# A change to a kernel

A Trainium2 kernel in raw Bass. Each change is traced through the code before it is run; then its result is given, and at the end why.

## The inputs

From the reference program:

~~~python
D_MODEL = 1024
BATCH = 1
SEQ = 1024
DEPTH = 1
DEC_BATCH = 1
DEC_SEQ = 256
PAST_LEN = 128
D_MIX = D_MODEL
HY_WIDTH = D_MIX // 2
HY_STREAMS = 3
SHORT_CONV = 3
FILT_BANDS = 16
FILT_EMB = 1 + 2 * FILT_BANDS
FILT_HIDDEN = 64
DECAY_TARGET = 1e-2
FAST_DECAY_PCT = 0.3
SLOW_DECAY_PCT = 1.5
N_HEADS = 8
QK_NOPE = 64
QK_ROPE = 32
QK_DIM = QK_NOPE + QK_ROPE
V_DIM = 64
MLA_WIDTH = N_HEADS * V_DIM
Q_LORA = 256
KV_LORA = 128
ROPE_THETA = 10000.0
Q_BLOCK = 128
D_FF = 4 * D_MODEL
PLE_DIM = 256
EPS = 1e-6
IN_COLS = HY_STREAMS * HY_WIDTH + Q_LORA + KV_LORA + QK_ROPE
kernel_name = "hymba_hyena_mla_encoder"
F32 = jnp.float32
~~~

The reference program's inputs, by name, type and shape:

~~~text
x_prompt: float32 [1, 1024, 1024]
x_sample: float32 [1, 256, 1024]
p_prompt: float32 [1, 1, 1024, 256]
p_sample: float32 [1, 1, 256, 256]
attn_norm_w: float32 [1, 1024]
w_in: float32 [1, 1024, 1952]
conv_w: float32 [1, 3, 1536]
conv_b: float32 [1, 1536]
filt_w1: float32 [1, 33, 64]
filt_b1: float32 [1, 64]
filt_freq: float32 [1, 64]
filt_w2: float32 [1, 64, 64]
filt_b2: float32 [1, 64]
filt_w3: float32 [1, 64, 1024]
filt_bias: float32 [1, 512]
q_a_norm_w: float32 [1, 256]
w_q_b: float32 [1, 256, 768]
kv_a_norm_w: float32 [1, 128]
w_kv_b: float32 [1, 128, 1024]
q_norm_w: float32 [1, 96]
k_norm_w: float32 [1, 96]
hy_out_norm_w: float32 [1, 512]
mla_out_norm_w: float32 [1, 512]
w_out: float32 [1, 1024, 1024]
mlp_norm_w: float32 [1, 1024]
w_mlp1: float32 [1, 1024, 4096]
w_mlp2: float32 [1, 4096, 1024]
w_ple_gate: float32 [1, 1024, 1024]
w_ple_proj: float32 [1, 256, 1024]
ple_norm_w: float32 [1, 1024]
~~~

## The kernel

This version passes the check below. Parts that the changes do not touch are left out, as marked.

~~~python
import math
from contextlib import ExitStack
import numpy as np
import concourse.bass as bass
from concourse import mybir
F32 = mybir.dt.float32
F32R = mybir.dt.float32r
ALU = mybir.AluOpType
ACT = mybir.ActivationFunctionType
AX = mybir.AxisListType
P = 128
D = 1024
LP, LS = 1024, 256
T = LP + LS
KD = D // P
HW = 512
CT = HW // P
NH, ROPE, QK = 8, 32, 96
EPS = 1e-6
BANK = 512
TOKENS = [(0, 512), (512, 512), (1024, 256)]
TZ = T + 1
SEG = [(0, 0, LP), (LP + 1, LP, LS)]
B_IN = 0
B_ATT = B_IN + 16
B_OUT = B_ATT + 9
# ... lines 27 to 29 left out
B_END = B_GATE + 8
J_IN = 0
# ... lines 32 to 38 stand in the diff
ADDED = [[1, 2] + [2 * m + 1 for m in range(2, 8)], [3, 4] + [2 * m + 2 for m in range(2, 8)]]
J_MLP = J_D + 21
# ... lines 41 to 56 left out
class Steps:
    def __init__(self, eng, sem):
        self.eng, self.sem, self.start, self.count = eng, sem, 0, 0
    def did(self, ins):
        ins.then_inc(self.sem, 1)
        self.count += 1
    def settle(self, but=0):
        self.eng.wait_ge(self.sem, self.start + self.count - but)
    def link(self, ins):
        self.did(ins)
        self.settle()
    def enter(self, i, per):
        self.before, self.per = self.start + self.count, per
        self.start, self.count = i * per + self.before, 0
    def leave(self, times):
        assert self.count == self.per, (self.count, self.per)
        self.start, self.count = self.before + times * self.per, 0
def build(nc, A, OUT):
    with ExitStack() as ctx:
        def sem(name):
            return ctx.enter_context(nc.semaphore(name))
        SLAB = 212448
        ctx.enter_context(nc.sbuf_tensor("slab", [P, SLAB // 4], F32))
        BASE = 16512
        def at(name, cols, offset, dt=F32, parts=P):
            assert offset % 32 == 0 and offset + 4 * cols <= SLAB - 32, (name, offset + 4 * cols)
            return nc.alloc_sbuf_tensor_at(name, [parts, cols], dt, offset=BASE + offset)
        TB, GB = 4 * T, 4 * BANK
        PRM, LSUM, NMAX, CON, RING = 0, 384, 704, 736, 1760
        R1 = RING + 6 * 4096
        R2 = R1 + 16 * TB
        ZB = -(-CT * 4 * TZ // 32) * 32
        R3 = R2 + 2 * ZB
        R4 = R3 + 4 * TB
        prm = at("prm", NPARAM, PRM)
# ... lines 92 to 97 stand in the diff
        ones, ident = con[:, 0:P], con[:, P:2 * P]
        wst = [at(f"wst{s}", 1024, RING + 4096 * s) for s in range(2)]
        wh = [at(f"wh{s}", 1024, RING + 4096 * (2 + s), F32R) for s in range(2)]
        wl = [at(f"wl{s}", 1024, RING + 4096 * (4 + s), F32R) for s in range(2)]
# ... lines 102 to 106 left out
        def par(name, k=0):
            return prm[:, PCOL[name] + k:PCOL[name] + k + 1]
# ... lines 109 to 127 left out
        zc = at("zc", CT * TZ, R2 + ZB)
# ... lines 129 to 145 left out
        om = x0c
        kroped, krsq, tabq = [at(n, T, R3 + k * TB) for k, n in enumerate(["kroped", "krsq", "tabq"])]
        con2 = at("con2", 560, R3 + 3 * TB)
        selq = con2[:, 0:1]
        selk = [con2[:, 8 * k:8 * k + 8] for k in range(1, 6)]
        spread = [con2[0:NH, 48 + P * k:48 + P * (k + 1)] for k in range(4)]
# ... lines 152 to 157 stand in the diff
        ql = [at(f"ql{s}", T, R1 + (8 + s) * TB, F32R) for s in range(2)]
        kh = [at(f"kh{s}", T, R1 + (10 + s) * TB, F32R) for s in range(2)]
        kl = [at(f"kl{s}", T, R1 + (12 + s) * TB, F32R) for s in range(2)]
        vs = at("vs", 10 * 256, R1 + 14 * TB, F32R)
        ex = [at(f"ex{s}", LP, R4 + 4096 * s) for s in range(2)]
        pth = [at(f"pth{s}", 8 * 256, R4 + 8192 + 8192 * s, F32R) for s in range(2)]
        ptl = [at(f"ptl{s}", 8 * 256, R4 + 24576 + 8192 * s, F32R) for s in range(2)]
        csq0, csq1, cf0, cf1, cf2, cf3 = [at(n, T, R4 + 8192 + k * TB) for k, n in
                                          enumerate(["csq0", "csq1", "cf0", "cf1", "cf2", "cf3"])]
        csq, cf, ksq = [csq0, csq1], [cf0, cf1, cf2, cf3], [csq0, csq1, cf0, cf1]
# ... lines 168 to 173 stand in the diff
        xhl = at("xhl", 8 * T, R2, F32R)
        xh = [tok(xhl, k) for k in range(4)] + [tok(XH, k) for k in range(4)]
# ... lines 176 to 182 left out
        ps = ctx.enter_context(nc.psum_tensor("ps", [P, 8 * BANK], F32))
        def acc(j):
            s = j % 2 * 3 * BANK
            return ps[:, s:s + T]
        def bank(k, n=BANK):
            return ps[:, k * BANK:k * BANK + n]
        def sub(t, k):
            return t[:, k * P:(k + 1) * P]
        prm_in, filt_in, decay_in = sem("prm_in"), sem("filt_in"), sem("decay_in")
        w_in0, w_in1 = sem("w_in0"), sem("w_in1")
        w_loaded = [w_in0, w_in1]
        w_hi, w_lo = sem("w_hi"), sem("w_lo")
        mm_done, acc_free = sem("mm_done"), sem("acc_free")
        dve_step = sem("dve_step")
        filt_mm, filt_arg, filt_sin, y_ready = sem("filt_mm"), sem("filt_arg"), sem("filt_sin"), sem("y_ready")
        kern_ev = sem("kern_ev")
        y_hi, y_lo, spec_mm, spec_free = sem("y_hi"), sem("y_lo"), sem("spec_mm"), sem("spec_free")
        table_in = [sem(f"table_in{k}") for k in range(4)]
        table_hi, table_lo = sem("table_hi"), sem("table_lo")
        kst_out0, kst_out1, kf_in0, kf_in1 = sem("kst_out0"), sem("kst_out1"), sem("kf_in0"), sem("kf_in1")
        kst_out, kf_in = [kst_out0, kst_out1], [kf_in0, kf_in1]
        x_in = [sem(f"x_in{k}") for k in range(KD)]
        x_sq, x_sum, x_hi, x_lo = sem("x_sq"), sem("x_sum"), sem("x_hi"), sem("x_lo")
        z_ready, zt_mm, zt_ev, hy_done = sem("z_ready"), sem("zt_mm"), sem("zt_ev"), sem("hy_done")
# ... lines 207 to 213 stand in the diff
        s_mm, s_max, s_exp, t_mm, t_hi, t_lo, pv_mm, o_cp, o_ev = [
            sem(n) for n in ("s_mm", "s_max", "s_exp", "t_mm", "t_hi", "t_lo", "pv_mm", "o_cp", "o_ev")]
        linv_ready, pst_in = sem("linv_ready"), sem("pst_in")
        xr_in = [sem(f"xr_in{k}") for k in range(KD)]
        ss_ready = sem("ss_ready")
        n_sq, n_sum, n_rt, n_hi, n_lo = [sem(n) for n in ("n_sq", "n_sum", "n_rt", "n_hi", "n_lo")]
# ... lines 220 to 230 stand in the diff
                sp.dma_start(wst[slot][:, :], A["wb"][bass.ds(b, 1)].rearrange("a p c -> p (a c)")
                             ).then_inc(w_loaded[slot], 16)
# ... lines 233 to 238 stand in the diff
                sp.dma_start(stage[g % 4], A["tab"][g][:, 0:BANK]).then_inc(table_in[g % 4], 16)
            sp.dma_start(feat[:, :], A["feat"]).then_inc(filt_in, 16)
# ... lines 241 to 265 left out
            sp.wait_ge(w_lo, 16)
            for n, (g, inverse) in enumerate(TABLES):
# ... lines 268 to 271 left out
                if not inverse:
                    if g >= 2:
# ... lines 274 to 289 stand in the diff
                sp.dma_start(tok(X, k), tok(A["xT"], k)).then_inc(xr_in[k], 16)
            with sp.Fori(0, 35) as i:
# ... lines 292 to 306 left out
        def _(act):
            fn = nc.scalar.activation
            def split(b, free=None, landed=None):
                act.wait_ge(w_loaded[b % 2], 16 * (b // 2 + 1) if landed is None else landed)
                if free is not None:
                    act.wait_ge(*free)
                fn(wh[b % 2][:, :], wst[b % 2][:, :], ACT.Copy).then_inc(w_hi, 1)
            def split_in(i, per, b, free):
                split(b, free, i * (8 * per) + 16 * (b // 2 + 1))
            def roots(job, n, done, cols=10, col=0, slot=None):
# ... lines 317 to 322 stand in the diff
            for layer in range(2):
                act.wait_ge(filt_arg, layer + 1)
                fn(fhid[:, :], farg[:, :], ACT.Sin).then_inc(filt_sin, 1)
            def spectrum_out(g):
# ... lines 327 to 329 left out
                fn(kst[g % 2][:, :], ps[:, g % 2 * 1024:g % 2 * 1024 + 1024], ACT.Copy).then_inc(spec_free, 1)
# ... lines 331 to 399 left out
            for g in range(8, 12):
                if g < GROUPS:
                    p_part(g, g % 2)
# ... lines 403 to 410 stand in the diff
            def key_squares(pair):
                act.wait_ge(mm_done, J_K + pair + 1)
# ... lines 413 to 419 stand in the diff
            fn(kroped[96:128, :], kroped[64:96, :], ACT.Copy).then_inc(kr_u, 1)
            act.wait_ge(mm_done, J_K + 5)
# ... lines 422 to 477 stand in the diff
                for c, o, n in SEG:
                    q = k % CT * TZ + c
                    ins = fn(XH[:, k * T + o:k * T + o + n], src[:, q:q + n], ACT.Identity, scale=w)
                ins.then_inc(n_hi, 1)
            def mixer_square(k, dst):
                for c, o, n in SEG:
                    q = k % CT * TZ + c
                    ins = fn(dst[:, o:o + n], (zc if k < CT else om)[:, q:q + n], ACT.Square)
                ins.then_inc(n_sq, 1)
# ... lines 487 to 498 stand in the diff
            side_root(0, HW)
            for k in range(CT):
                act.wait_ge(acc_free, SPREAD[k] + 1)
# ... lines 502 to 579 left out
            for m in range(KD):
# ... lines 581 to 589 left out
                fn(dsq[:, :], acc(j), ACT.Sigmoid).then_inc(acc_free, 1)
# ... lines 591 to 593 left out
        def _(pool):
            G = nc.gpsimd
            def lo_part(k, src, n):
                th, tl = tables[k]
                pool.wait_ge(table_hi, n)
                G.tensor_tensor(tl, src, th.bitcast(F32), ALU.subtract).then_inc(table_lo, 1)
            for g in range(GROUPS):
                lo_part(g % 4, stage[g % 4], g + 1)
# ... lines 602 to 607 stand in the diff
            st = Steps(dve, dve_step)
# ... lines 609 to 614 stand in the diff
                st.link(V.reciprocal(rinv[:, col:col + 10], root[:, col:col + 10]))
# ... lines 616 to 618 left out
            def tell(s):
                st.settle()
                dve.sem_inc(s, 1)
            def tt(o, a, b, op):
                st.did(V.tensor_tensor(o, a, b, op))
            def axpy(o, c, a, b, op=ALU.add):
                st.did(V.scalar_tensor_tensor(o, a, c, b, ALU.mult, op))
            def scale(o, a, c):
                st.did(V.tensor_scalar(o, a, c, None, ALU.mult))
# ... lines 628 to 634 left out
            for layer in range(2):
                bias, freq = par("filt_b1" if layer == 0 else "filt_b2"), par("filt_freq")
# ... lines 637 to 864 left out
            for g in range(8, GROUPS):
                product(g, g % 2, 80)
                dve.wait_ge(p_lo, g - 1)
# ... lines 868 to 874 stand in the diff
            I_ = lambda r: w[5 + 2 * (r - 1)]
            yt = zT[:, :].rearrange("p (c t) -> p c t", c=CT)
# ... lines 877 to 963 left out
            def gated(k):
                for c, o, n in SEG:
                    q = slice(k * TZ + c, k * TZ + c + n)
                    axpy(zc[:, q], par("filt_bias", k), zc[:, q], yt[:, k, o:o + n])
                st.settle()
# ... lines 969 to 976 stand in the diff
            def keys(pair):
# ... lines 978 to 986 left out
            V.tensor_tensor(krsq[:, :], tok(lat, 3), tok(lat, 3), ALU.mult).then_inc(kr_t, 1)
            dve.wait_ge(tab_in, 32)
            V.scalar_tensor_tensor(crot[:, :], tok(lat, 3), par("kr_norm"), ctab[:, :], ALU.mult, ALU.mult
# ... lines 990 to 996 stand in the diff
            dve.wait_ge(kr_u, 1)
            V.tensor_tensor(kroped[64:96, :], crot[64:96, :], cshift[64:96, :], ALU.add).then_inc(kr_s, 1)
            dve.wait_ge(kr_u, 2)
            dve.wait_ge(k_rt, 1)
# ... lines 1001 to 1082 stand in the diff
                src, w = (zc, par("hy_norm", k)) if k < CT else (om, par("mla_norm", k - CT))
                dve.wait_ge(n_hi, k + 1)
                for c, o, n in SEG:
                    q = k % CT * TZ + c
                    ins = V.scalar_tensor_tensor(XL[:, k * T + o:k * T + o + n], src[:, q:q + n], w,
# ... lines 1088 to 1249 left out
        def _(pe):
            mm = nc.tensor.matmul
            def passes(out, terms, first=True, last=True):
                n = len(terms)
                for k, ((ah, al), (bh, bl)) in enumerate(terms):
                    mm(out, ah, bh, start=first and k == 0, stop=False)
                    mm(out, ah, bl, start=False, stop=False)
                    ins = mm(out, al, bh, start=False, stop=last and k == n - 1)
                return ins
            def weights_ready(b):
                pe.wait_ge(w_lo, b + 1)
            def slot_ready(j):
                if not (isinstance(j, int) and j < 2):
                    pe.wait_ge(acc_free, j - 1)
            def linear(j, jslot, slot, subs, xs, waits=(), first=True, last=True, aside={}):
                if first:
                    slot_ready(j)
                for k, (s, (xh, xl)) in enumerate(zip(subs, xs)):
                    if waits:
                        pe.wait_ge(*waits[k])
                    for a, b in ((wh, xh), (wh, xl), (wl, xh)):
                        for o, n in TOKENS:
                            ins = mm(acc(jslot)[:, o:o + n], sub(a[slot], s), b[:, o:o + n],
                                     start=(first and k == 0 and a is wh and b is xh),
                                     stop=(last and k == len(subs) - 1 and a is wl))
                    if last and k == len(subs) - 1:
                        ins.then_inc(mm_done, 1)
                    for step in aside.get(k, ()):
                        step()
            def sums(j, jslot, squares, col=0, vec=None):
                for t in range(10):
                    ins = mm(acc(jslot)[:, col + t:col + t + 1], sub(squares, t), ones[:, 0:1] if vec is None else vec,
                             start=True, stop=True)
                return ins
# ... lines 1284 to 1379 left out
            lx = [(tok(LH, k), tok(LL, k)) for k in range(3)]
# ... lines 1381 to 1387 left out
            for o, n in TOKENS:
                for k, t in enumerate(ksq + [krsq]):
                    ins = mm(acc(J_K + 4)[0:NH, o:o + n], selk[k], t[:, o:o + n], start=(k == 0), stop=(k == 4))
# ... lines 1391 to 1470 stand in the diff
                ins = nc.tensor.transpose(acc(J_D)[0:NH, t * P:(t + 1) * P], lsum[:, t * NH:(t + 1) * NH], ident)
            ins.then_inc(mm_done, 1)
# ... lines 1473 to 1621 left out
    wb = np.zeros((B_END, 8, P, P), np.float32)
# ... lines 1623 to 1625 left out
    cols = [w_in[:, a:b] for a, b in order] + [np.concatenate([both, both], 1)]
    for c in range(CT):
        for part in (1, 2, 0):
# ... lines 1629 to 1636 left out
        wb[B_ATT, p] = kv[:, :, 0:64].reshape(P, P)
# ... lines 1638 to 1672 left out
def kernel(**inputs):
# ... lines 1674 to 1678 left out
    tabq, tabk = rotary_tables()
# ... lines 1680 to 1689 left out
    }
# ... lines 1691 to 1696 stand in the diff
    y = run_bass_kernel_spmd(nc, [arrays], core_ids=[0]).results[0]["yT"]
    y = np.asarray(y).reshape(P, KD, T).transpose(2, 1, 0).reshape(T, D)
    return np.ascontiguousarray(y[:LP])[None], np.ascontiguousarray(y[LP:])[None]
~~~

## The check

Each version is built for the chip and then run in the instruction-level simulator with its race detector on. The run must end, and the outputs must be finite and agree with the reference within bounds. A version can fail by a data race, a semaphore race, a deadlock, NaN or inf, wrong values, a read of memory that it has not written, or a refusal by the build. The simulator fills memory that was never written with NaN and refuses most reads of bytes that still belong to an earlier tile.

## Change 1, to the kernel above

~~~diff
--- before.py
+++ after.py
@@ -32,7 +32,7 @@
 J_LAT = J_IN + 18
 J_K = J_LAT + 3
 J_ATT = J_K + 5
-J_D = J_ATT + 24
+J_D = J_ATT
 SPREAD = [J_D + 2 + k for k in range(4)]
 W_OUT = [[J_D + 1, J_D + 6] + [J_D + 5 + 2 * m for m in range(2, 8)],
          [J_D + 7, J_D + 8] + [J_D + 6 + 2 * m for m in range(2, 8)]]
@@ -92,6 +92,8 @@
         lsum = at("lsum", 10 * NH, LSUM)
         nmax = at("nmax", 2, NMAX)
         con = at("con", 2 * P, CON)
+        qms = at("qms", 20, R4 + 8 * TB + 224)
+        mhalf = at("mhalf", 10, R4 + 8 * TB + 320)
         root = at("root", 20, R4 + 8 * TB)
         rinv = at("rinv", 20, R4 + 8 * TB + 96)
         gmax = at("gmax", 2, R4 + 8 * TB + 192)
@@ -152,6 +154,8 @@
         headsel = at("headsel", 2 * P, R3 + 3 * TB + 2304, parts=NH)
         oc = at("oc", 256, R3 + 3 * TB + 3328, parts=64)
         kinv = kroped[0:NH, :]
+        qsq = krsq
+        cfc = [wst[s][:, BANK:2 * BANK] for s in range(2)]
         LH = at("LH", 3 * T, R1, F32R)
         LL = at("LL", 3 * T, R1 + 3 * TB, F32R)
         qh = [at(f"qh{s}", T, R1 + (6 + s) * TB, F32R) for s in range(2)]
@@ -168,6 +172,8 @@
         crot, cshift = cf2, cf3
         ctab = at("ctab", T, R1 + 6 * TB)
         ctab2 = at("ctab2", T, R1 + 7 * TB)
+        vs0 = at("vs0", 10 * 256, R2 + ZB, F32R)
+        vs_ = [vs0, vs]
         linv = at("linv", T, R1 + 15 * TB, parts=NH)
         dsq, dss, drc, dt = [at(n, T, R3 + k * TB) for k, n in enumerate(["dsq", "dss", "drc", "dt"])]
         X = at("X", KD * T, R4)
@@ -207,7 +213,11 @@
         p_ready, p_hi, p_lo, inv_mm, inv_ev = [sem(n) for n in ("p_ready", "p_hi", "p_lo", "inv_mm", "inv_ev")]
         tab_in, con2_in, lat_n, lat_hi, lat_lo = [sem(n) for n in ("tab_in", "con2_in", "lat_n", "lat_hi", "lat_lo")]
         kr_t, kr_u, kr_s = sem("kr_t"), sem("kr_u"), sem("kr_s")
-        c_sq, c_rt, c_f, c_hi, c_lo, v_hi = [sem(n) for n in ("c_sq", "c_rt", "c_f", "c_hi", "c_lo", "v_hi")]
+        pq_mm, c_sq, c_f, c_hi, c_lo = [sem(n) for n in ("pq_mm", "c_sq", "c_f", "c_hi", "c_lo")]
+        qs_mm, qs_ev, rinv_ready, half_ready = [sem(n) for n in ("qs_mm", "qs_ev", "rinv_ready", "half_ready")]
+        ks_mm, v_mm, v_hi, v_lo = [sem(n) for n in ("ks_mm", "v_mm", "v_hi", "v_lo")]
+        hz_ready, hz_out = sem("hz_ready"), sem("hz_out")
+        hz_in = [sem(f"hz_in{k}") for k in range(CT)]
         k_sq, k_rt, kinv_ready, headsel_ready = [sem(n) for n in ("k_sq", "k_rt", "kinv_ready", "headsel_ready")]
         diag_ready, mix_add = sem("diag_ready"), sem("mix_add")
         side_mm, side_free, res_ready = sem("side_mm"), sem("side_free"), sem("res_ready")
@@ -220,11 +230,14 @@
         h_v, h_hi, h_lo = sem("h_v"), sem("h_hi"), sem("h_lo")
         pp_sq, sig_used, y_done, y_out = sem("pp_sq"), sem("sig_used"), sem("y_done"), sem("y_out")
         block = ctx.enter_context(nc.Block())
-        QT = [(h, t) for h in range(2) for t in range(10)]
-        NHALF = [2 if t < 8 else 1 for _, t in QT]
-        FIRST = [sum(NHALF[:s]) for s in range(21)]
-        def halves(s):
-            return [(FIRST[s] + e, 4 * e, 4) for e in range(2)] if QT[s][1] < 8 else [(FIRST[s], 0, 2)]
+        CHUNK = [(0, 512, 0, 4), (512, 512, 4, 8), (1024, 256, 8, 10)]
+        def om_col(o):
+            return o if o < LP else o + 1
+        def half_count(n):
+            return n // 10 * 18 + (2 * (n % 10) if n % 10 < 8 else 8 + n % 10)
+        def halves(n):
+            k = half_count(n)
+            return [(k, 0, 4), (k + 1, 4, 4)] if n % 10 < 8 else [(k, 0, 2)]
         @block.sync
         def _(sp):
             def load_block(b, slot):
@@ -233,6 +246,10 @@
             def load_next(b, slot):
                 sp.wait_ge(w_lo, b - 1)
                 load_block(b, slot)
+            def load_att(b):
+                if b >= B_ATT + 2:
+                    sp.wait_ge(w_lo, b - 1)
+                sp.dma_start(wst[b % 2][:, 0:BANK], A["wb"][b][:, 0:BANK]).then_inc(w_loaded[b % 2], 16)
             def load_forward(g):
                 if g >= 4:
                     sp.wait_ge(table_lo, g - 3)
@@ -274,16 +291,23 @@
                         sp.wait_ge(spec_free, GROUPS + g - 1)
                     sp.dma_start(kfr[g % 2][:, :], A["kf"][g]).then_inc(kf_in[g % 2], 16)
             sp.wait_ge(table_lo, 3 * GROUPS)
-            load_block(B_ATT, B_ATT % 2)
-            load_block(B_ATT + 1, (B_ATT + 1) % 2)
+            load_att(B_ATT)
+            load_att(B_ATT + 1)
             sp.wait_ge(hy_done, 1)
             sp.dma_start(ctab[:, :], A["tabk"]).then_inc(tab_in, 16)
             sp.dma_start(ctab2[:, :], A["tabq"]).then_inc(tab_in, 16)
             sp.wait_ge(kr_t, 2)
             sp.dma_start(con2[:, :], A["con2"]).then_inc(con2_in, 16)
-            with sp.Fori(0, 4) as i:
-                load_next(i * 2 + (B_ATT + 2), B_ATT % 2)
-                load_next(i * 2 + (B_ATT + 3), (B_ATT + 1) % 2)
+            for k in range(CT):
+                sp.wait_ge(hz_ready, k + 1)
+                sp.dma_start(A["hz"][k], zc[:, k * TZ:(k + 1) * TZ]).then_inc(hz_out, 16)
+            for b in range(B_ATT + 2, B_ATT + 9):
+                load_att(b)
+            sp.wait_ge(pv_mm, 30)
+            for k in range(CT):
+                sp.dma_start(zc[:, k * TZ:(k + 1) * TZ], A["hz"][k]).then_inc(hz_in[k], 16)
+            sp.wait_ge(c_lo, 48)
+            load_next(B_OUT, B_OUT % 2)
             load_next(B_OUT + 1, (B_OUT + 1) % 2)
             sp.wait_ge(o_ev, 40)
             for k in range(KD):
@@ -317,6 +341,11 @@
                 act.wait_ge(mm_done, job + 1)
                 fn(root[:, col:col + cols], acc(job if slot is None else slot)[:, col:col + cols], ACT.Sqrt,
                    bias=par("eps"), scale=1.0 / n).then_inc(done, 1)
+            def split_att(b, free=None):
+                act.wait_ge(w_loaded[b % 2], 16 * (b // 2 + 1))
+                if free is not None:
+                    act.wait_ge(*free)
+                fn(wh[b % 2][:, 0:BANK], wst[b % 2][:, 0:BANK], ACT.Copy).then_inc(w_hi, 1)
             def table_part(k, landed):
                 act.wait_ge(table_in[k], landed)
                 fn(tables[k][0], stage[k], ACT.Copy).then_inc(table_hi, 1)
@@ -403,8 +432,8 @@
                 inverse_out(g - 2, g % 2, Y[:, (g - 2) * 1024:(g - 1) * 1024])
                 if g < GROUPS:
                     z_table(g, 1)
-            split(B_ATT)
-            split(B_ATT + 1)
+            split_att(B_ATT)
+            split_att(B_ATT + 1)
             act.wait_ge(hy_done, 1)
             for k in (2, 0, 1):
                 fn(tok(LH, k), tok(lat, k), ACT.Copy).then_inc(lat_hi, 1)
@@ -413,7 +442,7 @@
                 fn(ksq[pair][:, :], acc(J_K + pair), ACT.Square).then_inc(k_sq, 1)
             for pair in range(4):
                 key_squares(pair)
-            split(B_ATT + 2, (mm_done, J_K + 4))
+            split_att(B_ATT + 2, (mm_done, J_K + 4))
             act.wait_ge(kr_t, 2)
             fn(cshift[64:96, :], crot[96:128, :], ACT.Copy).then_inc(kr_u, 1)
             act.wait_ge(kr_s, 1)
@@ -422,56 +451,75 @@
             act.wait_ge(lat_lo, 3)
             fn(kinv, acc(J_K + 4)[0:NH, :], ACT.Sqrt, bias=prm[0:NH, PCOL["eps"]:PCOL["eps"] + 1],
                scale=1.0 / QK).then_inc(k_rt, 1)
-            def output_lo(p, g):
-                act.wait_ge(pv_mm, p * 10 + (g + 1))
+            def output_lo(g):
+                act.wait_ge(pv_mm, g + 1)
                 if g:
-                    act.wait_ge(o_ev, p * 10 + g)
-                fn(oc[:, :], ps[64:128, (6 + g % 2) * BANK:(6 + g % 2) * BANK + 256], ACT.Copy).then_inc(o_cp, 1)
-            qh_kh = [qh[0], kh[0], qh[1], kh[1]]
-            with act.Fori(0, 4) as p:
-                def query_square(h):
-                    act.wait_ge(mm_done, p * 6 + (J_ATT + 2 * h + 1))
-                    fn(csq[h][:, :], acc(J_ATT + 2 * h), ACT.Square).then_inc(c_sq, 1)
-                def operand_hi(n):
-                    act.wait_ge(c_f, p * 4 + (n + 1))
-                    fn(qh_kh[n][:, :], cf[n][:, :], ACT.Copy).then_inc(c_hi, 1)
-                query_square(0)
-                operand_hi(0)
-                query_square(1)
-                operand_hi(1)
-                operand_hi(2)
-                roots(p * 6 + (J_ATT + 4), QK, c_rt, cols=20, slot=J_ATT + 4)
-                operand_hi(3)
-                def exponentials(s):
-                    h, t = QT[s]
-                    n = LP if t < 8 else LS
-                    act.wait_ge(s_max, p * 20 + (s + 1))
-                    if s >= 2:
-                        act.wait_ge(t_mm, p * 36 + FIRST[s - 1])
-                    fn(ex[s % 2][:, 0:n], ps[:, s % 2 * 1024:s % 2 * 1024 + n], ACT.Exp,
-                       bias=nmax[:, s % 2:s % 2 + 1], scale=rinv[:, h * 10 + t:h * 10 + t + 1],
-                       accum_out=lsum[:, bass.ds(p * 2 + (t * NH + h), 1)]).then_inc(s_exp, 1)
-                exponentials(0)
-                act.wait_ge(mm_done, p * 6 + (J_ATT + 6))
-                fn(vs[:, :].rearrange("p (t h s c) -> p t h s c", t=10, h=2, s=2)[:, :, :, 0, :],
-                   acc(J_ATT + 5).rearrange("p (t h c) -> p t h c", t=10, h=2), ACT.Copy).then_inc(v_hi, 1)
-                for s in range(20):
-                    g, u = s // 2, s % 2
-                    if g >= 2 and u == 0:
-                        act.wait_ge(pv_mm, p * 10 + (g - 1))
-                    for k, kt, kn in halves(s):
-                        act.wait_ge(t_mm, p * 36 + (k + 1))
-                        fn(pth[g % 2][:, :].rearrange("p (k q) -> p k q", k=8)[:, kt:kt + kn, u * P:(u + 1) * P],
-                           bank(4 + k % 2, kn * P).rearrange("p (k q) -> p k q", k=kn), ACT.Copy).then_inc(t_hi, 1)
-                    if s + 1 < 20:
-                        exponentials(s + 1)
-                    if s >= 3 and s % 2 == 1:
-                        output_lo(p, s // 2 - 1)
-                    if s == 4:
-                        split_in(p, 2, B_ATT + 3, (mm_done, p * 6 + (J_ATT + 3)))
-                    if s == 10:
-                        split_in(p, 2, B_ATT + 4, (mm_done, p * 6 + (J_ATT + 6)))
-                output_lo(p, 9)
+                    act.wait_ge(o_ev, g)
+                fn(oc[:, :], ps[64:128, 6 * BANK:6 * BANK + 256], ACT.Copy).then_inc(o_cp, 1)
+            def query_square(j, i):
+                o, n, _, _ = CHUNK[i]
+                act.wait_ge(pq_mm, 3 * j + i + 1)
+                if j and i == 0:
+                    act.wait_ge(qs_mm, j)
+                fn(qsq[:, o:o + n], bank(7, n), ACT.Square).then_inc(c_sq, 1)
+            def operand_hi(j, i):
+                o, n, _, _ = CHUNK[i % 3]
+                act.wait_ge(c_f, 6 * j + i + 1)
+                if j >= 2 and i == 0:
+                    act.wait_ge(s_mm, 10 * (j - 1))
+                dst = (qh if i < 3 else kh)[j % 2]
+                fn(dst[:, o:o + n], cfc[i % 2][:, 0:n], ACT.Copy).then_inc(c_hi, 1)
+            def value_hi(p, i):
+                o, n, ta, tb = CHUNK[i]
+                act.wait_ge(v_mm, 3 * p + i + 1)
+                if p == 0 and i == 0:
+                    act.wait_ge(hz_out, 16 * CT)
+                if p >= 2 and i == 0:
+                    act.wait_ge(pv_mm, 10 * (p - 1))
+                fn(vs_[p % 2][:, :].rearrange("p (t h s c) -> p t h s c", t=10, h=2, s=2)[:, ta:tb, :, 0, :],
+                   bank(7, n).rearrange("p (t h c) -> p t h c", t=tb - ta, h=2), ACT.Copy).then_inc(v_hi, 1)
+            def prepare(j, t):
+                if 1 <= t <= 3:
+                    operand_hi(j, t - 1)
+                if t < 3:
+                    query_square(j, t)
+                if 5 <= t <= 7:
+                    operand_hi(j, t - 2)
+                if t >= 7 and j % 2 == 0:
+                    value_hi(j // 2, t - 7)
+            def exponentials(n):
+                h, t = n // 10, n % 10
+                w = LP if t < 8 else LS
+                act.wait_ge(s_max, n + 1)
+                if n >= 2:
+                    act.wait_ge(t_mm, half_count(n - 1))
+                fn(ex[n % 2][:, 0:w], ps[:, n % 2 * 1024:n % 2 * 1024 + w], ACT.Exp,
+                   bias=nmax[:, n % 2:n % 2 + 1], scale=rinv[:, h % 2 * 10 + t:h % 2 * 10 + t + 1],
+                   accum_out=lsum[:, t * NH + h:t * NH + h + 1]).then_inc(s_exp, 1)
+            for t in range(10):
+                prepare(0, t)
+            exponentials(0)
+            for n in range(80):
+                h, t, g, u = n // 10, n % 10, n // 2, n % 2
+                if g >= 2 and u == 0:
+                    act.wait_ge(pv_mm, g - 1)
+                for k, kt, kn in halves(n):
+                    act.wait_ge(t_mm, k + 1)
+                    fn(pth[g % 2][:, :].rearrange("p (k q) -> p k q", k=8)[:, kt:kt + kn, u * P:(u + 1) * P],
+                       bank(4 + k % 2, kn * P).rearrange("p (k q) -> p k q", k=kn), ACT.Copy).then_inc(t_hi, 1)
+                if n + 1 < 80:
+                    exponentials(n + 1)
+                if n >= 3 and u == 1:
+                    output_lo(g - 1)
+                if h < 7:
+                    prepare(h + 1, t)
+                if h in (0, 2, 4) and t == 5:
+                    split_att(B_ATT + 3 + h, (pq_mm, 3 * h + 6))
+                if h in (0, 2, 4) and t == 8:
+                    split_att(B_ATT + 4 + h, (v_mm, 3 * (h // 2) + 3))
+                if h == 7 and t in (2, 5):
+                    split(B_OUT + t // 5, (pq_mm, 24) if t == 2 else (v_mm, 12))
+            output_lo(39)
             act.wait_ge(o_ev, 40)
             def mixer_hi(k):
                 src, w = (zc, par("hy_norm", k)) if k < CT else (om, par("mla_norm", k - CT))
@@ -487,12 +535,16 @@
             def side_root(q, n):
                 act.wait_ge(side_mm, 3 * q + 1)
                 fn(root[:, 0:10], bank(6)[:, 0:10], ACT.Sqrt, bias=par("eps"), scale=1.0 / n).then_inc(n_rt, 1)
+            act.wait_ge(hz_in[0], 16)
             mixer_square(0, dss)
+            act.wait_ge(hz_in[1], 16)
             mixer_square(1, dsq)
             mixer_hi(0)
+            act.wait_ge(hz_in[2], 16)
             mixer_square(2, drc)
             mixer_hi(1)
             act.wait_ge(mix_add, 1)
+            act.wait_ge(hz_in[3], 16)
             mixer_square(3, dsq)
             mixer_hi(2)
             mixer_hi(3)
@@ -602,6 +654,24 @@
             for n, (g, inverse) in enumerate(TABLES):
                 k = 2 * (g % 2) + inverse
                 lo_part(k, stage[k], GROUPS + n + 1)
+            def operand_lo(j, i):
+                o, n, _, _ = CHUNK[i % 3]
+                pool.wait_ge(c_hi, 6 * j + i + 1)
+                hi, lo = (qh, ql) if i < 3 else (kh, kl)
+                G.tensor_tensor(lo[j % 2][:, o:o + n], cfc[i % 2][:, 0:n], hi[j % 2][:, o:o + n].bitcast(F32),
+                                ALU.subtract).then_inc(c_lo, 1)
+            for j in range(NH):
+                for i in range(3):
+                    operand_lo(j, i)
+                pool.wait_ge(qs_ev, j + 1)
+                if j == 0:
+                    pool.wait_ge(half_ready, 1)
+                if j >= 2:
+                    pool.wait_ge(s_exp, 10 * (j - 1))
+                G.tensor_tensor(rinv[:, j % 2 * 10:j % 2 * 10 + 10], qms[:, j % 2 * 10:j % 2 * 10 + 10],
+                                mhalf[:, :], ALU.pow).then_inc(rinv_ready, 1)
+                for i in range(3, 6):
+                    operand_lo(j, i)
         @block.vector
         def _(dve):
             V = nc.vector
@@ -609,6 +679,10 @@
             def split(b, slot):
                 dve.wait_ge(w_hi, b + 1)
                 V.tensor_tensor(wl[slot][:, :], wst[slot][:, :], wh[slot][:, :].bitcast(F32),
+                                ALU.subtract).then_inc(w_lo, 1)
+            def split_att(b):
+                dve.wait_ge(w_hi, b + 1)
+                V.tensor_tensor(wl[b % 2][:, 0:BANK], wst[b % 2][:, 0:BANK], wh[b % 2][:, 0:BANK].bitcast(F32),
                                 ALU.subtract).then_inc(w_lo, 1)
             def diagonal(d, col=0):
                 st.settle()
@@ -868,7 +942,7 @@
                 product_sum(g, g % 2, False)
                 product_lo(g - 1, 1 - g % 2)
             product_lo(9, 1)
-            split(B_ATT, B_ATT % 2)
+            split_att(B_ATT)
             dve.wait_ge(inv_ev, 10)
             w = [tiles(Y, k) for k in range(20)]
             R_ = lambda r: w[4 + 2 * (r - 1)]
@@ -969,8 +1043,8 @@
                 for c, o, n in SEG:
                     q = slice(k * TZ + c, k * TZ + c + n)
                     tt(zc[:, q], zc[:, q], x0c[:, q], ALU.mult)
-                st.settle()
-            split(B_ATT + 1, (B_ATT + 1) % 2)
+                tell(hz_ready)
+            split_att(B_ATT + 1)
             for q, k in enumerate((2, 0, 1)):
                 dve.wait_ge(lat_hi, q + 1)
                 V.tensor_tensor(tok(LL, k), tok(lat, k), tok(LH, k).bitcast(F32), ALU.subtract).then_inc(lat_lo, 1)
@@ -990,7 +1064,7 @@
                                    ).then_inc(kr_t, 1)
             gated(2)
             keys(2)
-            split(B_ATT + 2, B_ATT % 2)
+            split_att(B_ATT + 2)
             gated(3)
             keys(3)
             scale(tabq[:, :], ctab2[:, :], par("q_norm"))
@@ -1001,82 +1075,93 @@
             st.link(V.reciprocal(kinv, kinv))
             tell(kinv_ready)
             dve.sem_inc(acc_free, 1)
-            with dve.Fori(0, 4) as p:
-                st.enter(p, 29)
-                lo, hi = [ql[0], kl[0], ql[1], kl[1]], [qh[0], kh[0], qh[1], kh[1]]
-                for h in range(2):
-                    scale(headsel[:, h * P:(h + 1) * P], ones[0:NH, :], ident[0:NH, bass.ds(p * 2 + h, 1)])
-                tell(headsel_ready)
-                def query(h):
-                    dve.wait_ge(c_sq, p * 2 + (h + 1))
-                    V.tensor_tensor(cf[2 * h][:, :], acc(J_ATT + 2 * h), tabq[:, :], ALU.mult).then_inc(c_f, 1)
-                    dve.wait_ge(c_f, p * 4 + (2 * h + 1))
-                    dve.sem_inc(acc_free, 1)
-                def key(h):
-                    dve.wait_ge(mm_done, p * 6 + (J_ATT + 2 * h + 2))
-                    r = acc(J_ATT + 2 * h + 1)
-                    for c, o, n in SEG:
-                        tt(cf[2 * h + 1][0:64, o:o + n], om[64 * h:64 * h + 64, bass.ds(p * TZ + c, n)],
-                           r[64 * h:64 * h + 64, o:o + n],
-                           ALU.mult)
-                    tt(cf[2 * h + 1][64:128, :], kroped[64:128, :], r[64:128, :], ALU.mult)
-                    tell(c_f)
-                    dve.sem_inc(acc_free, 1)
-                def lo_part(n):
-                    dve.wait_ge(c_hi, p * 4 + (n + 1))
-                    V.tensor_tensor(lo[n][:, :], cf[n][:, :], hi[n][:, :].bitcast(F32), ALU.subtract).then_inc(c_lo, 1)
-                query(0)
-                key(0)
-                lo_part(0)
-                query(1)
-                lo_part(1)
-                key(1)
-                lo_part(2)
-                dve.wait_ge(c_rt, p + 1)
-                st.did(V.reciprocal(rinv[:, :], root[:, :]))
-                tell(acc_free)
-                def output(g):
-                    h, gi = g // 5, g % 5
-                    dve.wait_ge(o_cp, p * 10 + (g + 1))
-                    V.tensor_tensor(om[64 * h:64 * h + 64, bass.ds(p * TZ + (256 * gi if gi < 4 else LP + 1), 256)],
-                                    bank(6 + g % 2, 256)[0:64, :], oc[:, :], ALU.add).then_inc(o_ev, 1)
-                def greatest(s):
-                    h, t = QT[s]
-                    n = LP if t < 8 else LS
-                    dve.wait_ge(s_mm, p * 20 + (s + 1))
-                    if s >= 2:
-                        dve.wait_ge(s_exp, p * 20 + (s - 1))
-                    st.link(V.tensor_reduce(gmax[:, s % 2:s % 2 + 1], ps[:, s % 2 * 1024:s % 2 * 1024 + n], AX.X,
-                                            ALU.max))
-                    V.tensor_scalar(nmax[:, s % 2:s % 2 + 1], gmax[:, s % 2:s % 2 + 1],
-                                    rinv[:, h * 10 + t:h * 10 + t + 1], -1.0, ALU.mult, ALU.mult).then_inc(s_max, 1)
-                greatest(0)
-                lo_part(3)
-                dve.wait_ge(v_hi, p + 1)
-                v5 = vs[:, :].rearrange("p (t h s c) -> p t h s c", t=10, h=2, s=2)
-                V.tensor_tensor(v5[:, :, :, 1, :], acc(J_ATT + 5).rearrange("p (t h c) -> p t h c", t=10, h=2),
-                                v5[:, :, :, 0, :].bitcast(F32), ALU.subtract).then_inc(acc_free, 1)
-                dve.wait_ge(acc_free, p * 6 + (J_ATT + 6))
-                greatest(1)
-                for s in range(20):
-                    g, u = s // 2, s % 2
-                    for k, kt, kn_ in halves(s):
-                        dve.wait_ge(t_hi, p * 36 + (k + 1))
-                        q = (slice(None), slice(kt, kt + kn_), slice(u * P, (u + 1) * P))
-                        V.tensor_tensor(ptl[g % 2][:, :].rearrange("p (k q) -> p k q", k=8)[q],
-                                        bank(4 + k % 2, kn_ * P).rearrange("p (k q) -> p k q", k=kn_),
-                                        pth[g % 2][:, :].rearrange("p (k q) -> p k q", k=8)[q].bitcast(F32),
-                                        ALU.subtract).then_inc(t_lo, 1)
-                    if s + 2 < 20:
-                        greatest(s + 2)
-                    if s >= 3 and s % 2 == 1:
-                        output(s // 2 - 1)
-                    if s == 4:
-                        split(p * 2 + (B_ATT + 3), (B_ATT + 1) % 2)
-                    if s == 10:
-                        split(p * 2 + (B_ATT + 4), B_ATT % 2)
-                output(9)
-                st.leave(4)
+            V.memset(mhalf[:, :], -0.5).then_inc(half_ready, 1)
+            def query(j, i):
+                o, n, _, _ = CHUNK[i]
+                dve.wait_ge(c_sq, 3 * j + i + 1)
+                if 6 * j + i >= 2:
+                    dve.wait_ge(c_lo, 6 * j + i - 1)
+                V.tensor_tensor(cfc[i % 2][:, 0:n], bank(7, n), tabq[:, o:o + n], ALU.mult).then_inc(c_f, 1)
+            def query_sums(j):
+                dve.wait_ge(qs_mm, j + 1)
+                V.tensor_scalar(qms[:, j % 2 * 10:j % 2 * 10 + 10], bank(7, 10), 1.0 / QK, par("eps"),
+                                ALU.mult, ALU.add).then_inc(qs_ev, 1)
+            def key(j, i):
+                o, n, _, _ = CHUNK[i]
+                p, e = j // 2, j % 2
+                rows = slice(64 * e, 64 * e + 64)
+                dst = cfc[(i + 3) % 2]
+                dve.wait_ge(ks_mm, 3 * j + i + 1)
+                dve.wait_ge(c_lo, 6 * j + i + 2)
+                V.tensor_tensor(dst[0:64, 0:n], om[rows, p * TZ + om_col(o):p * TZ + om_col(o) + n],
+                                ps[rows, 7 * BANK:7 * BANK + n], ALU.mult)
+                V.tensor_tensor(dst[64:128, 0:n], kroped[64:128, o:o + n], ps[64:128, 7 * BANK:7 * BANK + n],
+                                ALU.mult).then_inc(c_f, 1)
+            def value_lo(p, i):
+                o, n, ta, tb = CHUNK[i]
+                v5 = vs_[p % 2][:, :].rearrange("p (t h s c) -> p t h s c", t=10, h=2, s=2)
+                dve.wait_ge(v_hi, 3 * p + i + 1)
+                V.tensor_tensor(v5[:, ta:tb, :, 1, :], bank(7, n).rearrange("p (t h c) -> p t h c", t=tb - ta, h=2),
+                                v5[:, ta:tb, :, 0, :].bitcast(F32), ALU.subtract).then_inc(v_lo, 1)
+            def prepare(j, t):
+                if t == 0:
+                    if j >= 2:
+                        dve.wait_ge(ks_mm, 3 * (j - 1))
+                    scale(headsel[:, j % 2 * P:(j % 2 + 1) * P], ones[0:NH, :], ident[0:NH, j:j + 1])
+                    tell(headsel_ready)
+                if t < 3:
+                    query(j, t)
+                elif t == 3:
+                    query_sums(j)
+                elif t < 7:
+                    key(j, t - 4)
+                elif j % 2 == 0:
+                    value_lo(j // 2, t - 7)
+            def output(g):
+                h, gi = g // 5, g % 5
+                dve.wait_ge(o_cp, g + 1)
+                c = h // 2 * TZ + (256 * gi if gi < 4 else LP + 1)
+                V.tensor_tensor(om[64 * (h % 2):64 * (h % 2) + 64, c:c + 256],
+                                bank(6, 256)[0:64, :], oc[:, :], ALU.add).then_inc(o_ev, 1)
+            def greatest(n):
+                h, t = n // 10, n % 10
+                w = LP if t < 8 else LS
+                dve.wait_ge(s_mm, n + 1)
+                if n >= 2:
+                    dve.wait_ge(s_exp, n - 1)
+                if t == 0:
+                    dve.wait_ge(rinv_ready, h + 1)
+                st.link(V.tensor_reduce(gmax[:, n % 2:n % 2 + 1], ps[:, n % 2 * 1024:n % 2 * 1024 + w], AX.X,
+                                        ALU.max))
+                V.tensor_scalar(nmax[:, n % 2:n % 2 + 1], gmax[:, n % 2:n % 2 + 1],
+                                rinv[:, h % 2 * 10 + t:h % 2 * 10 + t + 1], -1.0, ALU.mult, ALU.mult
+                                ).then_inc(s_max, 1)
+            for t in range(10):
+                prepare(0, t)
+            greatest(0)
+            greatest(1)
+            for n in range(80):
+                h, t, g, u = n // 10, n % 10, n // 2, n % 2
+                for k, kt, kn_ in halves(n):
+                    dve.wait_ge(t_hi, k + 1)
+                    q = (slice(None), slice(kt, kt + kn_), slice(u * P, (u + 1) * P))
+                    V.tensor_tensor(ptl[g % 2][:, :].rearrange("p (k q) -> p k q", k=8)[q],
+                                    bank(4 + k % 2, kn_ * P).rearrange("p (k q) -> p k q", k=kn_),
+                                    pth[g % 2][:, :].rearrange("p (k q) -> p k q", k=8)[q].bitcast(F32),
+                                    ALU.subtract).then_inc(t_lo, 1)
+                if n + 2 < 80:
+                    greatest(n + 2)
+                if n >= 3 and u == 1:
+                    output(g - 1)
+                if h < 7:
+                    prepare(h + 1, t)
+                if h in (0, 2, 4) and t == 5:
+                    split_att(B_ATT + 3 + h)
+                if h in (0, 2, 4) and t == 8:
+                    split_att(B_ATT + 4 + h)
+                if h == 7 and t in (2, 5):
+                    split(B_OUT + t // 5, (B_OUT + t // 5) % 2)
+            output(39)
             dve.wait_ge(s_exp, 80)
             dve.wait_ge(o_ev, 40)
             def mixer_lo(k):
@@ -1391,80 +1476,111 @@
             ins.then_inc(mm_done, 1)
             pe.wait_ge(lat_lo, 3)
             pe.wait_ge(kr_u, 2)
-            with pe.Fori(0, 4) as p:
-                def jp(n):
-                    return p * 6 + (J_ATT + n)
-                A_, B_ = (B_ATT + 1) % 2, B_ATT % 2
-                weights_ready(p * 2 + (B_ATT + 1))
-                for h in range(2):
-                    linear(jp(2 * h), J_ATT + 2 * h, A_, (2 * h, 2 * h + 1), lx[0:2])
-                    if h == 0:
-                        pe.wait_ge(kinv_ready, 1)
-                        pe.wait_ge(headsel_ready, p + 1)
-                    slot_ready(jp(2 * h + 1))
-                    for o, n in TOKENS:
-                        ins = mm(acc(J_ATT + 2 * h + 1)[:, o:o + n], headsel[:, h * P:(h + 1) * P], kinv[:, o:o + n],
-                                 start=True, stop=True)
-                    ins.then_inc(mm_done, 1)
-                slot_ready(jp(4))
-                pe.wait_ge(c_sq, p * 2 + 2)
-                for h in range(2):
-                    ins = sums(jp(4), J_ATT + 4, csq[h], col=10 * h, vec=selq)
-                ins.then_inc(mm_done, 1)
-                def scores(s):
-                    h, t = QT[s]
-                    if s >= 2:
-                        pe.wait_ge(s_exp, p * 20 + (s - 1))
-                    if s == 0:
-                        pe.wait_ge(c_lo, p * 4 + 2)
-                        pe.wait_ge(acc_free, p * 6 + (J_ATT + 5))
-                    if s == 1:
-                        pe.wait_ge(acc_free, p * 6 + (J_ATT + 6))
-                    if s == 10:
-                        pe.wait_ge(c_lo, p * 4 + 4)
-                    keys = [(0, BANK), (BANK, BANK)] if t < 8 else [(LP, LS)]
-                    for a, b in ((qh, kh), (qh, kl), (ql, kh)):
-                        for n, (o, w) in enumerate(keys):
-                            ins = mm(bank(s % 2 * 2 + n, w), sub(a[h], t), b[h][:, o:o + w],
-                                     start=(a is qh and b is kh), stop=(a is ql))
-                    ins.then_inc(s_mm, 1)
-                def turn(s):
-                    pe.wait_ge(s_exp, p * 20 + (s + 1))
-                    for k, kt, kn in halves(s):
-                        if k >= 2:
-                            pe.wait_ge(t_lo, p * 36 + (k - 1))
-                        for e in range(kn):
-                            ins = nc.tensor.transpose(bank(4 + k % 2)[:, e * P:(e + 1) * P],
-                                                      ex[s % 2][:, (kt + e) * P:(kt + e + 1) * P], ident)
-                        ins.then_inc(t_mm, 1)
-                def values(g):
-                    h, gi = g // 5, g % 5
-                    pe.wait_ge(t_lo, p * 36 + FIRST[2 * g + 2])
-                    if g >= 2:
-                        pe.wait_ge(o_ev, p * 10 + (g - 1))
-                    kts = range(8) if gi < 4 else range(8, 10)
-                    for n, kt in enumerate(kts):
-                        for part in (pth, ptl):
-                            ins = mm(bank(6 + g % 2, 256), vs[:, kt * 256 + h * P:kt * 256 + (h + 1) * P],
-                                     part[g % 2][:, n * 256:(n + 1) * 256],
-                                     start=(n == 0 and part is pth), stop=(n == len(kts) - 1 and part is ptl))
-                    ins.then_inc(pv_mm, 1)
-                scores(0)
-                weights_ready(p * 2 + (B_ATT + 2))
-                slot_ready(jp(5))
+            def query(j, i):
+                o, n, _, _ = CHUNK[i]
+                w, e = (B_ATT + 1) % 2, j % 2
+                if i == 0:
+                    weights_ready(B_ATT + 1 + j // 2 * 2)
+                    if j:
+                        pe.wait_ge(c_f, 6 * j)
+                        pe.wait_ge(v_lo, 3 * ((j - 1) // 2 + 1))
+                else:
+                    pe.wait_ge(c_f, 6 * j + i)
+                for k in range(2):
+                    s_ = 2 * e + k
+                    for a, b in ((wh, LH), (wh, LL), (wl, LH)):
+                        ins = mm(bank(7, n), sub(a[w], s_), b[:, k * T + o:k * T + o + n],
+                                 start=(k == 0 and a is wh and b is LH), stop=(k == 1 and a is wl))
+                ins.then_inc(pq_mm, 1)
+            def query_sums(j):
+                pe.wait_ge(c_f, 6 * j + 3)
                 for t in range(10):
-                    ins = passes(acc(J_ATT + 5)[:, t * P:(t + 1) * P],
+                    ins = mm(bank(7)[:, t:t + 1], sub(qsq, t), selq, start=True, stop=True)
+                ins.then_inc(qs_mm, 1)
+            def key_scale(j, i):
+                o, n, _, _ = CHUNK[i]
+                if i == 0:
+                    pe.wait_ge(headsel_ready, j + 1)
+                    pe.wait_ge(qs_ev, j + 1)
+                else:
+                    pe.wait_ge(c_f, 6 * j + 3 + i)
+                mm(bank(7, n), headsel[:, j % 2 * P:(j % 2 + 1) * P], kinv[:, o:o + n], start=True, stop=True
+                   ).then_inc(ks_mm, 1)
+            def value(p, i):
+                _, _, ta, tb = CHUNK[i]
+                b = B_ATT % 2
+                if i == 0:
+                    weights_ready(B_ATT + 2 + 2 * p)
+                    pe.wait_ge(c_f, 12 * p + 6)
+                else:
+                    pe.wait_ge(v_lo, 3 * p + i)
+                for t in range(ta, tb):
+                    ins = passes(bank(7)[:, (t - ta) * P:(t - ta + 1) * P],
                                  [((LH[:, 2 * T + t * P:2 * T + (t + 1) * P], LL[:, 2 * T + t * P:2 * T + (t + 1) * P]),
-                                   (sub(wh[B_], 0), sub(wl[B_], 0)))])
-                ins.then_inc(mm_done, 1)
-                scores(1)
-                for s in range(20):
-                    turn(s)
-                    if s + 2 < 20:
-                        scores(s + 2)
-                    if s >= 2 and s % 2 == 0:
-                        values(s // 2 - 1)
-                values(9)
+                                   (sub(wh[b], 0), sub(wl[b], 0)))])
+                ins.then_inc(v_mm, 1)
+            def prepare(j, t):
+                if t < 3:
+                    query(j, t)
+                elif t == 3:
+                    query_sums(j)
+                elif t < 7:
+                    key_scale(j, t - 4)
+                elif j % 2 == 0:
+                    value(j // 2, t - 7)
+            def scores(n):
+                h, t = n // 10, n % 10
+                if n >= 2:
+                    pe.wait_ge(s_exp, n - 1)
+                else:
+                    pe.wait_ge(acc_free, J_ATT)
+                if t == 0:
+                    pe.wait_ge(c_lo, 6 * h + 6)
+                keys = [(0, BANK), (BANK, BANK)] if t < 8 else [(LP, LS)]
+                q, k = (qh[h % 2], ql[h % 2]), (kh[h % 2], kl[h % 2])
+                for a, b in ((0, 0), (0, 1), (1, 0)):
+                    for m, (o, w) in enumerate(keys):
+                        ins = mm(bank(n % 2 * 2 + m, w), sub(q[a], t), k[b][:, o:o + w],
+                                 start=(a == 0 and b == 0), stop=(a == 1))
+                ins.then_inc(s_mm, 1)
+            def turn(n):
+                pe.wait_ge(s_exp, n + 1)
+                for k, kt, kn in halves(n):
+                    if k >= 2:
+                        pe.wait_ge(t_lo, k - 1)
+                    for e in range(kn):
+                        ins = nc.tensor.transpose(bank(4 + k % 2)[:, e * P:(e + 1) * P],
+                                                  ex[n % 2][:, (kt + e) * P:(kt + e + 1) * P], ident)
+                    ins.then_inc(t_mm, 1)
+            def values(g):
+                h, gi = g // 5, g % 5
+                p, e = h // 2, h % 2
+                pe.wait_ge(t_lo, half_count(2 * g + 2))
+                if g:
+                    pe.wait_ge(o_ev, g)
+                if g % 10 == 0:
+                    pe.wait_ge(v_lo, 3 * p + 3)
+                kts = range(8) if gi < 4 else range(8, 10)
+                for n, kt in enumerate(kts):
+                    for part in (pth, ptl):
+                        ins = mm(bank(6, 256), vs_[p % 2][:, kt * 256 + e * P:kt * 256 + (e + 1) * P],
+                                 part[g % 2][:, n * 256:(n + 1) * 256],
+                                 start=(n == 0 and part is pth), stop=(n == len(kts) - 1 and part is ptl))
+                ins.then_inc(pv_mm, 1)
+            pe.wait_ge(kinv_ready, 1)
+            for t in range(10):
+                prepare(0, t)
+            scores(0)
+            scores(1)
+            for n in range(80):
+                turn(n)
+                if n + 2 < 80:
+                    scores(n + 2)
+                if n >= 2 and n % 2 == 0:
+                    values(n // 2 - 1)
+                if n < 70:
+                    prepare(n // 10 + 1, n % 10)
+            values(39)
             slot_ready(J_D)
             pe.wait_ge(linv_ready, 1)
             for t in range(10):
@@ -1691,6 +1807,7 @@
     nc = bacc.Bacc("TRN2", target_bir_lowering=False, num_devices=1)
     aps = {k: nc.dram_tensor(k, v.shape, F32, kind="ExternalInput").ap()
            for k, v in arrays.items()}
+    aps["hz"] = nc.dram_tensor("hz", (CT, P, TZ), F32, kind="Internal").ap()
     aps["kf"] = nc.dram_tensor("kf", (GROUPS, P, 1024), F32, kind="Internal").ap()
     out = nc.dram_tensor("yT", (P, KD * T), F32, kind="ExternalOutput").ap()
     build(nc, aps, out)
~~~

### Trace

1. The hunks in diff order:
   - J_D becomes J_ATT.
   - `qms` and `mhalf` are new, at R4+8*TB+224 and +320.
   - `qsq` aliases `krsq`. `cfc` is the right half of each `wst`. `vs0` sits at R2+ZB, over `zc`.
   - Semaphores pq_mm, qs_*, ks_mm, v_mm, v_lo, hz_* are new; c_rt is gone. CHUNK and `half_count` replace QT and FIRST.
   - SP: `load_att` moves 512 columns. `zc` is stored to `hz`, blocks 18 to 24 are loaded, `zc` is reloaded, then B_OUT is loaded.
   - ACT: `split_att`, and an unrolled 80-step attention with `prepare`. The mixer squares wait on hz_in.
   - Pool: `operand_lo`, and a pow for `rinv`.
   - DVE: `split_att`, `tell(hz_ready)` in `gated`, and an unrolled attention on banks 7 and 6.
   - PE: the same attention, with query, key and value products in bank 7.
   - Host: DRAM tensor `hz`.

2. Job numbers. J_LAT = 18, J_K = 21, J_ATT = 26, so J_D = 26, where it was 50. Parity is unchanged. The removed loop raised mm_done by 6 per trip (two `linear`, two headsel products, sums, value) and acc_free by 6 per trip. Both drop by 24, which matches the new J_D.

3. Does `slot_ready(J_D)` still protect banks 0 to 2? It now asks for acc_free of 25, which holds before attention starts. PE's last scores and turns are ordered otherwise: `turn(79)` waits for s_exp 80 and `values(39)` waits for t_lo half_count(80) = 144. Both precede the transposes on the PE queue.

4. Space. R1 = 26336, R2 = 108256, ZB = 20512, R3 = 149280, R4 = 169760. `mhalf` ends at 210720 + 320 + 40 = 211080, below 212416. The offsets are multiples of 32. `vs0` takes 10240 of the 20496 bytes of `zc`.

5. `cfc` against `wst`. `load_att` writes columns 0 to 511 and `cfc` is 512 to 1023, so they are disjoint. The full load of B_OUT = 25 overwrites `cfc[1]`, but `sp.wait_ge(c_lo, 48)` stands first, and 8 heads times 6 is 48. Queries use subs 0 to 3 of a block and the value sub 0, all inside 512 columns.

6. `cfc` rotation. ACT reads `cfc[i % 2]` for i = 0..5; `key` writes `cfc[(i + 3) % 2]`, slots 1, 0, 1 for operands 3, 4, 5. These match. `query(0, 2)` waits for c_lo 1, the release of operand 0; `key(0, 0)` waits for c_lo 2, the release of operand 1. The reuse is ordered.

7. Bank 7. PE writes chunk i, ACT squares it and raises c_sq, DVE waits for c_sq, reads, and raises c_f; PE's next chunk waits for c_f 6j+i+1. `query_sums` waits for c_f 6j+3, `key_scale(j, 0)` for qs_ev, `value(p, 0)` for c_f 12p+6, and the next query for v_lo. No two engines meet in the bank, which the Trainium skill's PSUM page names as a collision even for two reads.

8. `vs0` over `zc`. `value_hi(0, 0)` waits for hz_out 64, four stores of 16. The reload waits for pv_mm 30, the end of pair 2, which is the last user of `vs0`. The store-to-load order through DRAM follows through hz_out, v_hi, v_lo and pv_mm. The Trainium skill's DMA page requires the full completion count before a dependent DMA, and 64 is all four.

9. Can the SP stream reach its loads? B_ATT = 16, CT = 4. SP issues load_att(16) and load_att(17), the tables and con2, and then:
   `for k in range(CT): sp.wait_ge(hz_ready, k + 1)` followed by a store,
   and only afterwards `for b in range(B_ATT + 2, B_ATT + 9): load_att(b)`.
   Block 18 is therefore issued only once hz_ready has reached 4.

10. Who raises hz_ready to 4? Only `tell(hz_ready)` at the end of `gated(k)`. It stands at function-body level, after the second `for`, so it fires once per call. Four calls are needed, and the last is `gated(3)`.

11. Where does `gated(3)` stand on DVE? The printed order is `gated(2)`, `keys(2)`, `split_att(B_ATT + 2)`, `gated(3)`, `keys(3)`. `split_att(18)` begins with `dve.wait_ge(w_hi, b + 1)`, which is w_hi 19. Increments 1 to 18 come from blocks 0 to 17, and the 19th comes from ACT's `split_att(B_ATT + 2, (mm_done, J_K + 4))`.

12. Can ACT give it? Its first line is `act.wait_ge(w_loaded[0], 16 * (18 // 2 + 1))`, that is 160. Even blocks 0 to 16 are nine loads and give 144. The missing 16 is the DMA of block 18, which SP has not issued. Later splits (19, 20, ...) lie behind this one on ACT and cannot supply w_hi 19.

13. Does another path load block 18? The old code had `load_next(i * 2 + (B_ATT + 2), ...)` directly after con2, with no wait on DVE's gating. That loop is deleted, and the new range is the only load of block 18. The prologue loads only 16 and 17.
   The cycle: SP waits for hz_ready 4 (value 3). DVE waits for w_hi 19 (value 18). ACT waits for w_loaded[0] 160 (value 144). None can move, and PE stalls behind them.

14. Could timing avoid it? Each stream is in program order and every wait is on a fixed count, so no schedule escapes. The hidden body of `keys` cannot help, since it runs before `split_att(18)` or after `gated(3)`.

15. The remaining loop. At n = 8 `scores(10)` needs c_lo 12, which Pool raises once ACT's `prepare(1, 7)` at n = 7 has raised c_hi to 12. Splits 19 and 20 wait for pq_mm 6 and v_mm 3, both already issued. No second cycle appears. Pool's `ALU.pow` on a [P,10] SBUF operand has `mhalf` written before half_ready and `qms` before qs_ev; whether the builder takes pow there, the Trainium skill does not say.

16. Weighing. The three-way cycle of steps 9 to 13 is certain and comes before attention starts. The only rival is an unknown refusal of pow, with no printed line for it. The forecast is a hang among SP, DVE and ACT over block 18.

Verdict before the run: it deadlocks (chance of passing: 3 in 100).

### Result

The version deadlocked.

~~~text
DeadlockException: Deadlock detected!
simulate(): machine quiescent with 13 timeline(s) still parked — deadlock:
  Core 0: ACT waits for SP, SP waits for DVE, DVE waits for ACT.
  The program has branches, so an instruction said to be still to come may never run.
  Core 0: ACT is stuck at I-736 (EventSemaphore, just before kernel.py:348): w_in0 (Sem103) is 144 and must be >= 160. SP I-311 (DMACopy, kernel.py:252) would add 16, but comes 1 instruction after I-309, where SP is stuck; 7 more instructions would add to it.
  Core 0: SP is stuck at I-309 (DMACopy, kernel.py:303): hz_ready (Sem171) is 3 and must be >= 4. DVE I-3101 (EventSemaphore, just before kernel.py:701) would add 1, but comes 5 instructions after I-3094, where DVE is stuck.
  Co
~~~

## Trying a fix

Steps 9 to 13 found this cycle. ACT's w_in0 at 144 of 160 is block 18's missing load; SP's hz_ready at 3 of 4 is the missing gated(3). DVE's own line is cut off. Block 18's load has to precede the hz waits.

~~~diff
--- before.py
+++ after.py
@@ -299,8 +299,9 @@
             sp.wait_ge(kr_t, 2)
             sp.dma_start(con2[:, :], A["con2"]).then_inc(con2_in, 16)
+            load_att(B_ATT + 2)
             for k in range(CT):
                 sp.wait_ge(hz_ready, k + 1)
                 sp.dma_start(A["hz"][k], zc[:, k * TZ:(k + 1) * TZ]).then_inc(hz_out, 16)
-            for b in range(B_ATT + 2, B_ATT + 9):
+            for b in range(B_ATT + 3, B_ATT + 9):
                 load_att(b)
             sp.wait_ge(pv_mm, 30)
~~~

Block 18 now needs only w_lo 17 and kr_t 2, both raised before DVE's split_att(18), so w_in0 reaches 160 and gated(3) can run. Each block is still loaded once, and the load leaves columns 512 to 1023 alone. Remaining risks are Pool's pow, in attention that the hang hid, and the hz store reading column 1024 of each zc tile, which gated does not write. These weigh moderately. Chance of passing: 66 in 100.

The patched version passed the check.

The run confirms that loading block 18 ahead of the `hz` waits cures the fault; it was in the simulator, not on a chip. Pool's pow and the store of column 1024, both named as risks in the forecast, passed the check. The patch gives up no part of the change: blocks 18 to 24 are still loaded once each. It adds no wait.

## Why change 1 failed

The deciding rule comes from the code: each engine runs its waits in program order, on fixed counts, so a load placed behind a wait cannot supply what that wait depends on.

In the original kernel the `Fori` with `load_next` stood directly after con2, with no hz wait before it. That order protected block 18.

A chip would hang too, since none of the three waits can ever be met. No chip run is shown.

The trace in hindsight. The forecast of a hang was right, and steps 9 to 13 decided it. Step 10 leaned on calls of `gated` for k 0 and 1 that stand in left-out lines; the printed value 3 bears out three earlier increments. Step 15 left open whether the builder takes `ALU.pow` on Pool, and found no second cycle. The patched version keeps both the pow and the attention loop, so the check accepts them; neither was run on a chip.

To carry over. When a change puts waits for another engine's progress into a DMA issuing stream, take each load that now stands behind them and check whether that engine needs the load, directly or through other engines, before its last awaited increment.
